# A change to a kernel

A Trainium2 kernel in raw Bass. Each change is traced through the code before it is run; then its result is given, and at the end why.

## The inputs

From the reference program:

~~~python
D_MODEL = 1024
BATCH = 1
SEQ = 256
DEPTH = 2
RET_HEADS = 4
RET_DK = 64
RET_DV = 64
RET_CHUNK = 128
ROPE_BASE = 10000.0
RWKV_HEADS = 6
RWKV_HEAD = 64
RWKV_W = RWKV_HEADS * RWKV_HEAD
DECAY_LORA = 64
AAA_LORA = 64
GATE_LORA = 128
RWKV_GN_EPS = 64e-5
GLA_HEADS = 4
GLA_DK = 48
GLA_DV = 96
GLA_GATE_LORA = 16
GLA_GATE_NORMALIZER = 16.0
GLA_CHUNK = 64
D_MIX = RET_HEADS * RET_DV + RWKV_W + GLA_HEADS * GLA_DV
PEER_HEADS = 8
PEER_NKEYS = 128
PEER_NEXPERTS = PEER_NKEYS * PEER_NKEYS
PEER_QDIM = 256
PEER_QHALF = PEER_QDIM // 2
PEER_TOPK = 16
PEER_BLOCK = 128
NORM_EPS = 1e-6
HEAD_NORM_EPS = 1e-5
RET_SIZES = (RET_HEADS * RET_DK, RET_HEADS * RET_DK, RET_HEADS * RET_DV, RET_HEADS * RET_DV)
RWKV_SIZES = (RWKV_W, RWKV_W, RWKV_W, DECAY_LORA, AAA_LORA, GATE_LORA)
GLA_SIZES = (GLA_HEADS * GLA_DK, GLA_HEADS * GLA_DK, GLA_HEADS * GLA_DV, GLA_GATE_LORA, GLA_HEADS * GLA_DV)
GROUP_SIZES = (sum(RET_SIZES), sum(RWKV_SIZES), sum(GLA_SIZES))
def setup_inputs(seed: int = 0) -> dict:
    key = jax.random.key(seed)
    ks = iter(jax.random.split(key, 32))
    nrm = lambda shape, scale: jax.random.normal(next(ks), shape, jnp.float32) * scale
    L = DEPTH
    return {
        "x": nrm((BATCH, SEQ, D_MODEL), 1.0),
        "norm_mix": 1.0 + nrm((L, D_MODEL), 0.02),
        "norm_ffn": 1.0 + nrm((L, D_MODEL), 0.02),
        "norm_final": 1.0 + nrm((D_MODEL,), 0.02),
        "w_in": nrm((L, D_MODEL, D_IN), D_MODEL ** -0.5),
        "w_out": nrm((L, D_MIX, D_MODEL), D_MIX ** -0.5),
        "rwkv_mu": jax.random.uniform(next(ks), (L, sum(RWKV_SIZES)), jnp.float32),
        "rwkv_w_up": nrm((L, DECAY_LORA, RWKV_W), 0.5 * DECAY_LORA ** -0.5),
        "rwkv_w_bias": jax.random.uniform(next(ks), (L, RWKV_W), jnp.float32, -6.0, 1.0),
        "rwkv_a_up": nrm((L, AAA_LORA, RWKV_W), AAA_LORA ** -0.5),
        "rwkv_a_bias": nrm((L, RWKV_W), 0.5),
        "rwkv_g_up": nrm((L, GATE_LORA, RWKV_W), GATE_LORA ** -0.5),
        "rwkv_k_k": 0.85 + nrm((L, RWKV_W), 0.1),
        "rwkv_k_a": 1.0 + nrm((L, RWKV_W), 0.1),
        "rwkv_r_k": nrm((L, RWKV_HEADS, RWKV_HEAD), 0.1),
        "rwkv_ln_w": 1.0 + nrm((L, RWKV_W), 0.02),
        "rwkv_ln_b": nrm((L, RWKV_W), 0.02),
        "gla_gk_up": nrm((L, GLA_GATE_LORA, GLA_HEADS * GLA_DK), GLA_GATE_LORA ** -0.5),
        "gla_gk_bias": nrm((L, GLA_HEADS * GLA_DK), 0.5),
        "gla_norm_w": 1.0 + nrm((L, GLA_HEADS * GLA_DV), 0.02),
        "peer_w_q": nrm((L, D_MODEL, PEER_HEADS * PEER_QDIM), D_MODEL ** -0.5),
        "peer_sub_keys": nrm((L, PEER_HEADS, 2, PEER_NKEYS, PEER_QHALF), PEER_QHALF ** -0.5),
        "peer_u": nrm((L, PEER_NEXPERTS, D_MODEL), D_MODEL ** -0.5),
        "peer_v": nrm((L, PEER_NEXPERTS, D_MODEL), PEER_TOPK ** -0.5),
    }
def setup_inputs(seed=0):
    import zlib
    import numpy as np
    out = dict(_drawn_inputs(seed))
    spreads = {}
    factors = {'norm_final': 9.046,
     'rwkv_ln_w': 2.903,
     'rwkv_ln_b': 3.049,
     'gla_norm_w': 2.971,
     'norm_ffn': 3.118}
    for name, (base, spread) in spreads.items():
        noise = np.random.default_rng([zlib.crc32(name.encode()), seed]).standard_normal(out[name].shape)
        drawn = base * np.exp(spread * noise) if base else spread * noise
        out[name] = __import__('jax').numpy.asarray(drawn.astype(out[name].dtype))
    for name, factor in factors.items():
        out[name] = (out[name] * factor).astype(out[name].dtype)
    return out
~~~

## The kernel

This version passes the check below. Parts that the changes do not touch are left out, as marked.

~~~python
from contextlib import ExitStack
import numpy as np
import concourse.bass as bass
from concourse import mybir
F32 = mybir.dt.float32
F32R = mybir.dt.float32r
U32 = mybir.dt.uint32
I32 = mybir.dt.int32
ALU = mybir.AluOpType
ACT = mybir.ActivationFunctionType
AX = mybir.AxisListType
P = 128
S = 256
NT = S // P
D = 1024
DC = D // P
# ... lines 17 to 22 left out
N_IN = 15
N_CH = 8
N_OUT = 4
OUT_CHUNKS = [0, 1, 5, 6, 7, 2, 3, 4]
N_EARLY = 5
PH, TOPK, NKEYS = 8, 16, 128
NEG = -3.0e38
N_BODY, POOL_BODIES, EXP_BODY, GATE_BODY, SEL_BODY = 32, 9, 10, 11, 14
KEY_LOAD = N_IN + N_OUT
N_RING = KEY_LOAD + 1 + PH
# ... lines 33 to 38 stand in the diff
NC = sum(CAND_ROWS)
C_MIX, C_FFN, C_MU, C_WB, C_AB, C_KK, C_KA, C_RK, C_GB = 0, 8, 16, 27, 30, 33, 36, 39, 42
N_COLS = 44
W_WA, W_G, W_GK = 0, 384, 768
N_SMALL = 1024
K_ID, K_IOTA = 0, 128
N_CONST = 256
LEVELS = [1, 2, 4, 8, 16, 32, 64]
X_MASK2 = 0
X_LOW = 256
# ... lines 49 to 55 left out
def trunk(nc, x_in, w_in, w_out, cols, small, rows, norm_final, w_q, keys, u_t, v_t, const, xconst, out):
    with ExitStack() as ctx:
# ... lines 58 to 65 left out
        X = sb("x_res", [P, NT, D])
        HT = sb("h_t", [P, DC, S])
        HTH = sb("h_t_hi", [P, DC, S], F32R)
        HTL = sb("h_t_lo", [P, DC, S], F32R)
# ... lines 70 to 74 left out
        KONST = sb("const_sb", [P, N_CONST])
        COLS = sb("cols_sb", [P, N_COLS])
        IDXQ = sb("idx_quads", [P, S // 4, 8])
        GATET = sb("gate_t", [P, S])
        NEGI1 = sb("neg_i1", [P, S])
        NEGATE = sb("neg_gate", [P, S])
        HOTX = sb("hot_extra", [P, 1024])
        STAT = sb("stat", [P, 96])
# ... lines 83 to 85 left out
        PS = ctx.enter_context(nc.psum_tensor("ps", [P, 8, 512], F32))
        ident = KONST[:, K_ID:K_ID + 128]
        iota = KONST[:, K_IOTA:K_IOTA + 128]
# ... lines 89 to 95 left out
        HN = big(NT * D).rearrange("p (t d) -> p t d", t=NT)
# ... lines 97 to 136 left out
        OT = HT
        used[0] = 0
        QT = big(16 * S).rearrange("p (b n) -> p b n", b=16)
        HNF = big(NT * D).rearrange("p (t d) -> p t d", t=NT)
        KEYS = big(16 * P).rearrange("p (b n) -> p b n", b=16)
        used[0] = 4 * (SEL_BODY + 1) * S
# ... lines 143 to 154 left out
        HOT = [v.rearrange("p (m n) -> p m n", m=8) for v in (ht_flat[:, 0:1024], ht_flat[:, 1024:2048], HOTX[:, :])]
# ... lines 156 to 161 left out
        ring_free, keys_copied = sem("ring_free"), sem("keys_copied")
        sumsq_ready, rms_ready, rstd_ready = sem("sumsq_ready"), sem("rms_ready"), sem("rstd_ready")
# ... lines 164 to 179 left out
        var_ready, sd_ready = sem("var_ready"), sem("sd_ready")
# ... lines 181 to 187 left out
        mix_ready, rwkv_ready = sem("mix_ready"), sem("rwkv_ready")
        ot_done, ot_out = sem("ot_done"), sem("ot_out")
        res_done, res_out = sem("res_done"), sem("res_out")
# ... lines 191 to 199 left out
        hot_eq, hot_gate, hot_pool, quad_done, quad_out = (sem(n) for n in ("hot_eq", "hot_gate", "hot_pool", "quad_done", "quad_out"))
# ... lines 201 to 208 left out
        def freed(n):
# ... lines 210 to 215 left out
            return ring_free, WHOLE.index(n) + 1
# ... lines 217 to 223 left out
        def _(sp):
# ... lines 225 to 228 left out
            sp.dma_start(X[:, :, :], x_in.rearrange("a (t p) d -> p (a t) d", p=P)).then_inc(const_landed, 16)
            sp.dma_start(KONST[:, :], const).then_inc(const_landed, 16)
            first_loads(0)
            with sp.Fori(0, L) as l:
# ... lines 233 to 235 left out
                src = ([w_in[l, g] for g in range(N_IN)] + [w_out[l, g] for g in range(N_OUT)] + [keys[l]]
# ... lines 237 to 243 left out
                with sp.Fori(1, POOL_BODIES + 1) as j:
# ... lines 245 to 247 left out
                with sp.Fori(1, N_BODY - POOL_BODIES) as j:
# ... lines 249 to 257 left out
                with sp.Fori(1, 32) as j:
# ... lines 259 to 268 left out
                sp.sem_inc(go, 1)
# ... lines 270 to 275 left out
        def _(pe):
            pe.wait_ge(const_landed, 32)
            def turn_h(src, k):
                for t in range(NT):
                    pe.wait_ge(h_ready, NT * k + t + 1)
                    for c in range(DC):
# ... lines 282 to 284 left out
            def split_products(i, lo, done, bank):
                for m in range(4):
# ... lines 287 to 290 left out
                    for c in range(4):
# ... lines 292 to 294 left out
                        mm = pe.matmul(o, w_lo_m[:, c, :], HTH[:, d, :], start=False, stop=d == DC - 1)
                    mm.then_inc(w_done, 1)
            def group(g):
# ... lines 298 to 308 left out
                wb = RING[:, g % 2, :].rearrange("p (b c n) -> p b c n", b=2, c=DC)
                w = RING[:, g % 2, :].rearrange("p (c n) -> p c n", c=DC)
                for b in range(2):
                    o = PS[:, g % 4, b * 256:(b + 1) * 256]
                    for c in range(DC):
                        if g < N_CH:
                            mm = pe.matmul(o, wb[:, b, c, :], HT[:, c, :], start=c == 0, stop=c == DC - 1)
                        else:
                            mm = pe.matmul(o, HT[:, c, b * P:(b + 1) * P], w[:, c, :], start=c == 0, stop=c == DC - 1)
                mm.then_inc(proj_done, 1)
                pe.wait_ge(proj_done, WHOLE.index(g) + 1)
                pe.sem_inc(ring_free, 1)
# ... lines 321 to 358 left out
            def units():
# ... lines 360 to 372 left out
                pe.wait_ge(proj_out, N_IN)
# ... lines 374 to 387 left out
            def invert():
                pe.wait_ge(mrow_out, 4 + 3)
                pe.wait_ge(bk_out, 2)
                for n, b in enumerate(LEVELS[1:]):
# ... lines 392 to 396 left out
                            mm = pe.matmul(PS[:, 2 * k + h // 4, (h % 4) * P:(h % 4 + 1) * P], MASKED[:, u, 0, :], TI[:, u, :],
                                           start=True, stop=True)
                        mm.then_inc(y_done, 1)
                    for k in range(NT):
                        pe.wait_ge(y_out, 2 * n + k + 1)
                        for h in range(NH):
                            u = k * NH + h
                            first = Y[:, u, :].rearrange("p (q a b) -> p q a b", a=2, b=b)[:, :, 0, :]
                            second = TT[:, u, :].rearrange("p (q a b) -> p q a b", a=2, b=b)[:, :, 1, :]
                            pe.matmul(PS[:, 4 + 2 * k, h * 64:(h + 1) * 64], TT[:, u, :], first, start=True, stop=True)
# ... lines 407 to 412 stand in the diff
                        pe.wait_ge(state_out, 1)
                        pe.wait_ge(chunk_o_out, 1)
                    for h in range(NH):
                        c, r = h // 2, slice(64 * (h % 2), 64 * (h % 2) + 64)
                        o, v = PS[:, 4 * (h % 2), c * 64:(c + 1) * 64], VTOK[:, k, h * 64:(h + 1) * 64]
                        mm = pe.matmul(o, MASKED[:, k * NH + h, 2, :], v, start=True, stop=k == 0)
# ... lines 419 to 429 stand in the diff
                        o = PS[:, 2 + 3 * (h % 2), c * 64:(c + 1) * 64]
                        pe.matmul(o, MASKED[:, k * NH + h, 1, :], XU[:, 1, h * 64:(h + 1) * 64], start=True, stop=False)
                        mm = pe.matmul(o, MASKED[:, k * NH + h, 3, :], VTOK[:, k, h * 64:(h + 1) * 64], start=False, stop=k == 0)
                        if k:
                            mm = pe.matmul(o, AR[r, c, k, 1, :], STATE[r, c, :], start=False, stop=True)
                    mm.then_inc(chunk_o, 1)
                    if k == 0:
                        for h in range(NH):
                            r = slice(64 * (h % 2), 64 * (h % 2) + 64)
                            o, hc = PS[r, 3, (h // 2) * 64:(h // 2 + 1) * 64], slice(h * 64, (h + 1) * 64)
# ... lines 440 to 445 stand in the diff
                    pe.wait_ge(rot_ready, t + 1)
                    for b in range(4):
                        mm = pe.transpose(PS[:, 6 + t, b * P:(b + 1) * P],
                                          ROT[:, t, 2 * b:2 * b + 2, :, :], ident)
                    mm.then_inc(rot_done, 1)
            def scores(b, bank):
                for i in range(2):
                    r = slice(64 * i, 64 * i + 64)
                    pe.matmul(PS[:, bank + i, 0:256], QKT[r, 2 + b, 0:P], QKT[r, b, :], start=True, stop=True)
                    pe.matmul(PS[:, bank + i, 256:384], QKT[r, 2 + b, P:S], QKT[r, b, P:S], start=True, stop=True).then_inc(score_done, 1)
# ... lines 456 to 483 left out
            def gla_outputs():
                pe.wait_ge(proj_out, N_IN)
# ... lines 486 to 488 left out
                        v = [ZGLA[:, j, h * GDV:(h + 1) * GDV] for j in range(NT)]
                        if t == 0:
                            mm = pe.matmul(o, GACC[:, 0, h, :], v[0], start=True, stop=True)
                        else:
                            pe.matmul(o, GACC[:, 2, h, :], v[0], start=True, stop=False)
                            mm = pe.matmul(o, GACC[:, 1, h, :], v[1], start=False, stop=True)
                    mm.then_inc(gla_o, 1)
            def turn_out(first, last):
                for t in range(NT):
# ... lines 498 to 528 stand in the diff
                    n = kn + 1 + g
                    if g == 0:
                        pe.wait_ge(ht_ready, 8)
                        pe.wait_ge(res_out, 4)
                    if g >= 4:
                        pe.wait_ge(q_out, g - 3)
                    if g in Q_SPLIT:
                        if g == Q_SPLIT[0]:
                            pe.wait_ge(split_ready, 4)
                        split_products(SPLIT.index(n), w_lo_q, 4 * (SPLIT.index(n) - len(IN_SPLIT)), g % 4)
                        continue
                    pe.wait_ge(ring_landed[n % 2], 16 * (n // 2))
                    w = RING[:, n % 2, :].rearrange("p (b c n) -> p b c n", b=2, c=DC)
                    for b in range(2):
                        for c in range(DC):
                            mm = pe.matmul(PS[:, g % 4, b * 256:(b + 1) * 256], w[:, b, c, :], HT[:, c, :],
                                           start=c == 0, stop=c == DC - 1)
                    mm.then_inc(q_done, 1)
                    pe.wait_ge(q_done, 1)
                    pe.sem_inc(ring_free, 1)
# ... lines 549 to 564 left out
            def u_half(m, j, first, pool):
# ... lines 566 to 579 left out
                for c in range(4):
# ... lines 581 to 583 left out
                    mm = pe.matmul(o, w_lo[:, c, :], HTH[:, d, :], start=False, stop=d == DC - 1)
                mm.then_inc(u_done, 1)
            def quad(i, q, first):
# ... lines 587 to 590 left out
                for t in range(4):
                    mm = pe.matmul(PS[:, i, t * P:(t + 1) * P], HOT[i][:, 4 + t, :], HOT[i][:, t, :], start=True, stop=True)
                mm.then_inc(quad_done, 1)
            def v_half(m, j, first):
# ... lines 595 to 597 left out
                for t in range(NT):
# ... lines 599 to 601 left out
                    pe.matmul(o, a_hi_t, EH[:, m % 4, :], start=start, stop=False, skip_group_check=True)
                    pe.matmul(o, a_hi_t, EL[:, m % 4, :], start=False, stop=False, skip_group_check=True)
                    mm = pe.matmul(o, a_lo_t, EH[:, m % 4, :], start=False, stop=True, skip_group_check=True)
                mm.then_inc(v_done, 1)
            with pe.Fori(0, L) as l:
                turn_h(HN, 0)
# ... lines 608 to 652 left out
                turn_h(HNF, 1)
# ... lines 654 to 656 left out
                pe.sem_inc(passed, 1)
                with pe.Fori(1, POOL_BODIES) as j:
                    for m in range(8):
                        u_half(m, j, False, True)
                with pe.Fori(POOL_BODIES, SEL_BODY) as j:
# ... lines 662 to 664 left out
                with pe.Fori(SEL_BODY, N_BODY) as j:
# ... lines 666 to 670 left out
                with pe.Fori(1, 21) as q:
# ... lines 672 to 676 left out
                with pe.Fori(1, 32) as j:
                    for m in range(8):
                        v_half(m, j, False)
                pe.sem_inc(peer_done, 1)
                pe.wait_ge(v_done, 256)
                pe.sem_inc(arrived, 1)
                pe.wait_ge(go, l + 1)
        @block.scalar
        def _(act):
            act.wait_ge(const_landed, 32)
            steps = [0]
            def link(ins):
# ... lines 689 to 697 stand in the diff
            def evac_h(col, k):
                for c in range(DC):
                    if c % 4 == 0:
                        act.wait_ge(h_turned, 4 * k + c // 4 + 1)
                    ins = act.activation(HT[:, c, 0:P], PS[:, c // 4, (c % 4) * P:(c % 4 + 1) * P], ACT.Identity, scale=COLS[:, col + c:col + c + 1])
                    if c % 4 == 3:
                        ins.then_inc(ht_ready, 1)
            def w_split(i):
                n = SPLIT[i]
                if n == 1:
# ... lines 708 to 732 left out
            def keys_out():
                n = N_IN + N_OUT
                act.wait_ge(ring_landed[n % 2], 16 * (n // 2))
                link(act.copy(KEYS, RING[:, n % 2, :].rearrange("p (b n) -> p b n", b=16)))
                act.sem_inc(keys_copied, 1)
# ... lines 738 to 743 left out
                    act.wait_ge(u_done, 8 * j + m - 3)
                act.copy(EH[:, m % 4, :], RING[:, m // 4, (m % 4) * 512:(m % 4 + 1) * 512]).then_inc(u_hi, 1)
            def u_gelu(e, j):
                act.wait_ge(u_done, 8 * j + 2 * e + 2)
                act.activation(ACTS[:, 4 * j + e, :], PS[:, 4 + e % 2, 0:S], ACT.Gelu).then_inc(u_act, 1)
            def u_body(j, first):
                for m in range(8):
                    u_split(m, j, first)
                    if m == 1 and not first:
                        u_gelu(-1, j)
# ... lines 754 to 768 stand in the diff
            def v_split(m, j, first):
                if m % 4 == 0:
                    act.wait_ge(vring[m // 4], 16 * (j + 1))
                if first and m < 4:
                    if m == 0:
                        act.wait_ge(u_done, 256)
                else:
                    act.wait_ge(v_done, 8 * j + m - 3)
                act.copy(EH[:, m % 4, :], RING[:, m // 4, (m % 4) * 512:(m % 4 + 1) * 512]).then_inc(v_hi, 1)
            def a_split(e, j, first):
                if first and e < 2:
                    if e == 0:
                        act.wait_ge(quad_out, 64)
                else:
                    act.wait_ge(v_done, 8 * j + 2 * e - 2)
# ... lines 784 to 790 stand in the diff
                w_split(0)
                act.wait_ge(ht_ready, 4)
                act.copy(HTH[:, :, :], HT[:, :, :]).then_inc(split_ready, 1)
                for g in range(7):
                    evac_group(g)
                    if g + 1 < len(IN_SPLIT):
                        w_split(g + 1)
                act.wait_ge(mixed, 6)
                act.activation(FM[0:64, 0, :], FM[0:64, 0, :], ACT.Tanh).then_inc(tanh_ready, 1)
                act.activation(FM[:, 1, :], FM[:, 1, :], ACT.Sigmoid).then_inc(sig_ready, 1)
                act.wait_ge(gk_out, 1)
                link(act.activation(GE[:, 0, :, :], GB[:, :, :], ACT.Abs))
                link(act.activation(GE[:, 0, :, :], GE[:, 0, :, :], ACT.Exp, scale=-1.0))
# ... lines 804 to 812 left out
                for c in range(CT):
                    for k in range(NT):
                        n = 16 + 2 * (c * NT + k)
                        act.activation(E1[:, c, k, :], CUM[:, c, k, :], ACT.Exp, bias=STAT[:, n:n + 1])
                        act.activation(E2[:, c, k * P:(k + 1) * P], CUM[:, c, k, 1:129], ACT.Exp, scale=-1.0, bias=STAT[:, n + 1:n + 2])
                act.activation(STAT[:, 28:31], CUM[:, :, 1, 64], ACT.Exp).then_inc(exp_ready, 1)
                act.wait_ge(kkmax_ready, 1)
                act.activation(KKN[:, :, :], KKN[:, :, :], ACT.Sqrt).then_inc(kksqrt_ready, 1)
# ... lines 821 to 844 left out
                act.copy(HN[:, :, 0:256], PS[:, 4:6, 0:256]).then_inc(ret_o_out, 1)
# ... lines 846 to 849 left out
                for t in range(NT):
                    act.wait_ge(gla_o, t + 1)
                    act.copy(HN[:, t, 640:1024], PS[:, t, 0:384]).then_inc(gla_o_out, 1)
# ... lines 853 to 856 left out
                act.wait_ge(gla_o_out, 2)
                for t in range(NT):
                    for h in range(RH):
                        act.activation(RSQ[:, t, h * 64:(h + 1) * 64], HN[:, t, h * 64:(h + 1) * 64], ACT.Square, accum_out=STAT[:, 64 + 4 * t + h:65 + 4 * t + h])
                    for h in range(GH):
                        o = 640 + h * GDV
                        ins = act.activation(GSQ[:, t, o - 640:o - 640 + GDV], HN[:, t, o:o + GDV], ACT.Square, accum_out=STAT[:, 72 + 4 * t + h:73 + 4 * t + h])
                ins.then_inc(sq_ready, 1)
                act.wait_ge(proj_out, N_IN)
                act.activation(ZRET[:, :, 768:1024], ZRET[:, :, 768:1024], ACT.Silu).then_inc(silu_ready, 1)
# ... lines 867 to 883 stand in the diff
                act.wait_ge(ht_ready, 8)
                act.copy(HTH[:, :, :], HT[:, :, :]).then_inc(split_ready, 1)
                w_split(len(IN_SPLIT))
                for g in range(PH):
                    act.wait_ge(*q_group_done(g))
                    act.copy(QT[:, 2 * g:2 * g + 2, :], PS[:, g % 4, :].rearrange("p (b n) -> p b n", b=2)).then_inc(q_out, 1)
                    if g + 2 < PH:
                        w_split(len(IN_SPLIT) + g + 1)
                for t in range(NT):
                    for m in range(4):
                        act.wait_ge(sc_done, 4 * t + m + 1)
                        act.copy(SC[:, 16 * t + 4 * m:16 * t + 4 * m + 4, :], PS[:, 4 + m, :].rearrange("p (b n) -> p b n", b=4)).then_inc(sc_out, 1)
                u_body(0, True)
                act.sem_inc(passed, 1)
                with act.Fori(1, EXP_BODY) as j:
# ... lines 899 to 905 stand in the diff
                    act.wait_ge(sel_done, i + 1)
                    src = PS[:, i, 0:S]
                    if i == 0:
                        act.mul(NEGI1[:, :], src, -1.0)
                    if i == 2:
                        act.mul(NEGATE[:, :], src, -1.0)
                    if i < 2:
                        act.copy(pair[:, 1 - i], src.rearrange("p (q t) -> p q t", t=4)).then_inc(sel_out, 1)
                    else:
                        act.copy(GATET[:, :], src).then_inc(sel_out, 1)
                with act.Fori(SEL_BODY, N_BODY) as j:
                    u_body(j, False)
# ... lines 918 to 921 left out
                with act.Fori(1, 21) as q:
# ... lines 923 to 930 left out
                with act.Fori(1, 32) as j:
# ... lines 932 to 936 left out
                act.sem_inc(arrived, 1)
                act.wait_ge(go, l + 1)
            for t in range(NT):
                act.activation(YOUT[:, t, :], X[:, t, :], ACT.Square, accum_out=STAT[:, t:t + 1]).then_inc(final_ss, 1)
            act.wait_ge(final_ms, 1)
            act.activation(STAT[:, 2:4], STAT[:, 0:2], ACT.Sqrt).then_inc(final_rt, 1)
        @block.vector
        def _(dve):
# ... lines 945 to 950 left out
            def norm_rows(k, dst):
                dve.wait_ge(sumsq_ready, NT * (k + 1))
                a = 4 * k
                link(dve.tensor_scalar(STAT[:, a:a + 2], STAT[:, a:a + 2], 1.0 / D, NORM_EPS, ALU.mult, ALU.add))
                dve.sem_inc(rms_ready, 1)
                dve.wait_ge(rstd_ready, k + 1)
                link(dve.reciprocal(STAT[:, a:a + 2], STAT[:, a + 2:a + 4]))
                for t in range(NT):
                    dve.tensor_scalar(dst[:, t, :], X[:, t, :], STAT[:, a + t:a + t + 1], None, ALU.mult).then_inc(h_ready, 1)
            def evac_h(col, k):
                for c in range(DC):
# ... lines 962 to 973 left out
            def mix(g):
# ... lines 975 to 984 left out
                dve.sem_inc(mixed, 1)
            def col(n, c):
                return COLS[:, n + c:n + c + 1]
            def rwkv_prep():
# ... lines 989 to 998 left out
                for c in range(CT):
                    for k in range(NT):
                        ins = dve.tensor_tensor_scan(CUM[:, c, k, 1:129], XC[:, X_ONES:X_ONES + 1].broadcast_to([P, P]), E2[:, c, k * P:(k + 1) * P], 0.0, ALU.mult, ALU.add)
                link(ins)
                for c in range(CT):
                    for k in range(NT):
                        n = 16 + 2 * (c * NT + k)
                        dve.tensor_scalar(STAT[:, n:n + 1], CUM[:, c, k, 64:65], -1.0, None, ALU.mult)
                        ins = dve.tensor_copy(STAT[:, n + 1:n + 2], CUM[:, c, k, 64:65])
                link(ins)
                dve.sem_inc(cum_ready, 1)
# ... lines 1010 to 1016 left out
                dve.sem_inc(kkmax_ready, 1)
# ... lines 1018 to 1020 left out
                dve.sem_inc(rk_ready, 1)
# ... lines 1022 to 1033 left out
                link(dve.tensor_tensor(STAT[:, 28:31], STAT[:, 28:31], E1[:, :, 0, 128], ALU.mult))
                dve.sem_inc(ab_ready, 1)
            def gla_gates():
# ... lines 1037 to 1040 left out
                dve.sem_inc(gk_out, 1)
# ... lines 1042 to 1044 left out
                for b in range(2):
                    ins = dve.tensor_tensor_scan(GB[:, b, :], XC[:, X_ONES:X_ONES + 1].broadcast_to([P, S]), GX[:, 0, b, :], 0.0, ALU.mult, ALU.add)
                ins.then_inc(gcum_ready, 1)
            def rwkv_units():
                mask2 = XC[:, X_MASK2:X_MASK2 + 256].unsqueeze(1).broadcast_to([P, 2, 256])
# ... lines 1050 to 1053 left out
                low1 = XC[:, X_LOW:X_LOW + P].unsqueeze(1).broadcast_to([P, 4, P])
                up1 = XC[:, X_UP:X_UP + P].unsqueeze(1).broadcast_to([P, 12, P])
                id12 = ident.unsqueeze(1).broadcast_to([P, 12, P])
                ti_pairs = TI.rearrange("p (e r) n -> p r e n", r=2)
                for m in range(4):
                    n, e0, r = (4, 0, m) if m < 2 else (2, 4, m - 2)
                    dve.wait_ge(mrow_done, m + 1)
                    dve.tensor_tensor(ti_pairs[:, r, e0:e0 + n, :], PS[:, 2 * r + e0 // 4, 0:n * P].rearrange("p (u n) -> p u n", u=n), low1[:, 0:n, :],
                                      ALU.mult).then_inc(mrow_out, 1)
                dve.wait_ge(unit_out, 12)
                dve.wait_ge(mrow_out, 4)
                dve.tensor_tensor(TI[:, :, :], TI[:, :, :], id12, ALU.add).then_inc(mrow_out, 1)
                dve.tensor_tensor(TT[:, :, :], MASKED[:, :, 0, :], up1, ALU.mult).then_inc(mrow_out, 1)
# ... lines 1067 to 1077 stand in the diff
                    for k in range(NT):
                        dve.wait_ge(y_done, 2 * n + k + 1)
                        u0 = k * NH
                        dve.tensor_tensor(Y[:, u0:u0 + NH, :], PS[:, 2 * k:2 * k + 2, :].rearrange("p a n -> p (a n)")[:, 0:768].rearrange("p (u n) -> p u n", u=NH),
                                          low.unsqueeze(1).broadcast_to([P, NH, P]), ALU.mult).then_inc(y_out, 1)
                    for k in range(NT):
                        dve.wait_ge(z_done, 2 * n + k + 1)
                        u0 = k * NH
                        for i, dst in enumerate((TI, TT)):
                            z = PS[:, 4 + 2 * k + i, 0:384]
                            if b < 64:
                                half = dst[:, u0:u0 + NH, :].rearrange("p u (q a b) -> p (u q) a b", a=2, b=b)[:, :, i, :]
                                zz = z.rearrange("p (m b) -> p m b", b=b)
                            else:
                                half = dst[:, u0:u0 + NH, 64 * i:64 * i + 64]
# ... lines 1093 to 1095 left out
            def rwkv_chunks():
                for k in range(NT):
# ... lines 1098 to 1103 left out
                    if k == 0:
                        dve.wait_ge(state_done, 1)
                        dve.tensor_tensor(STATE[:, :, :], PS[:, 3, 0:192].rearrange("p (c n) -> p c n", c=CT),
                                          STAT[:, 28:31].unsqueeze(2).broadcast_to([P, CT, 64]), ALU.mult).then_inc(state_out, 1)
                    dve.wait_ge(chunk_o, k + 1)
                    for r in range(2):
                        ins = dve.tensor_copy(HN[:, k, 256:640].rearrange("p (c r n) -> p r c n", c=CT, r=2)[:, r], PS[:, 2 + 3 * r, 0:192].rearrange("p (c n) -> p c n", c=CT))
                    ins.then_inc(chunk_o_out, 1)
            def rwkv_out():
                dve.wait_ge(chunk_o_out, 2)
                O = HN[:, :, 256:640]
                for t in range(NT):
                    ins = dve.tensor_reduce(STAT[:, 32 + 6 * t:38 + 6 * t], O[:, t, :].rearrange("p (h n) -> p h n", h=NH), AX.X, ALU.add)
                link(ins)
                link(dve.tensor_scalar(STAT[:, 32:44], STAT[:, 32:44], 1.0 / 64, None, ALU.mult))
                for t in range(NT):
                    o = O[:, t, :].rearrange("p (h n) -> p h n", h=NH)
                    ins = dve.tensor_tensor(o, o, STAT[:, 32 + 6 * t:38 + 6 * t].unsqueeze(2).broadcast_to([P, NH, 64]), ALU.subtract)
                link(ins)
                link(dve.tensor_tensor(XB[:, :, :], O, O, ALU.mult))
                link(dve.tensor_reduce(STAT[:, 32:44], XB[:, :, :].rearrange("p t (h n) -> p (t h) n", h=NH), AX.X, ALU.add))
                link(dve.tensor_scalar(STAT[:, 32:44], STAT[:, 32:44], 1.0 / 64, GN_EPS, ALU.mult, ALU.add))
                dve.sem_inc(var_ready, 1)
                dve.wait_ge(sd_ready, 1)
                link(dve.reciprocal(STAT[:, 44:56], STAT[:, 44:56]))
                for t in range(NT):
                    o = O[:, t, :].rearrange("p (h n) -> p h n", h=NH)
                    link(dve.tensor_tensor(o, o, STAT[:, 44 + 6 * t:50 + 6 * t].unsqueeze(2).broadcast_to([P, NH, 64]), ALU.mult))
                    link(dve.tensor_tensor(O[:, t, :], O[:, t, :], ROWS[:, 0:384], ALU.mult))
                    link(dve.tensor_tensor(O[:, t, :], O[:, t, :], ROWS[:, 384:768], ALU.add))
                    link(dve.tensor_tensor(XB[:, t, :].rearrange("p (h n) -> p h n", h=NH), VTOK[:, t, :].rearrange("p (h n) -> p h n", h=NH),
                                           GG[:, t, 384:390].unsqueeze(2).broadcast_to([P, NH, 64]), ALU.mult))
                    link(dve.tensor_tensor(O[:, t, :], O[:, t, :], XB[:, t, :], ALU.add))
                    link(dve.tensor_tensor(O[:, t, :], O[:, t, :], GG[:, t, 0:384], ALU.mult))
            def rotate():
                dve.wait_ge(proj_out, 10)
                for t in range(NT):
                    z = ZRET[:, t, 0:512].rearrange("p (g h c) -> p g h c", g=8, h=2)
                    rope = XC[:, X_ROPE + 64 * t:X_ROPE + 64 * (t + 1)].rearrange("p (a c) -> p a c", a=2)
                    cos, sin = (rope[:, a, :].unsqueeze(1).broadcast_to([P, 8, 32]) for a in range(2))
# ... lines 1144 to 1150 left out
                    dve.sem_inc(rot_ready, 1)
# ... lines 1152 to 1160 left out
            def level(n, bank):
# ... lines 1162 to 1164 left out
                for r in range(2):
                    if n < 8:
                        mask = masks[n].bitcast(U32).unsqueeze(1).unsqueeze(1).broadcast_to([P, NT, 2, P])
# ... lines 1168 to 1171 left out
            def topk():
# ... lines 1173 to 1192 left out
                for i in range(8):
                    n = CAND_ROWS[i]
                    dve.tensor_tensor(CAND[:, :, o:o + n], v[:, :, 0, i:i + 1].broadcast_to([P, 16, n]), v[:, :, 1, 0:n], ALU.add)
                    dve.scalar_tensor_tensor(CIDX[:, :, o:o + n], x[:, :, 0, i:i + 1].broadcast_to([P, 16, n]), float(NKEYS), x[:, :, 1, 0:n], ALU.mult, ALU.add)
                    o += n
                dve.tensor_tensor(CAND[:, :, o:o + 8], v[:, :, 0, 8:16], v[:, :, 1, 0:1].broadcast_to([P, 16, 8]), ALU.add)
                link(dve.scalar_tensor_tensor(CIDX[:, :, o:o + 8], x[:, :, 0, 8:16], float(NKEYS), x[:, :, 1, 0:1].broadcast_to([P, 16, 8]), ALU.mult, ALU.add))
# ... lines 1200 to 1212 left out
                link(dve.tensor_tensor(GATE[:, :, :], TOPV[:, :, :], TOPV[:, :, 0:1].broadcast_to([P, 16, 16]), ALU.subtract))
                dve.sem_inc(gdiff_ready, 1)
                link(dve.tensor_copy(POSF[:, :, :], POS[:, :, :].bitcast(U32)))
                cpos = iota[:, 0:NC].unsqueeze(1).broadcast_to([P, 16, NC])
                for u in range(16):
                    e = EQ[:, u % 2, :, :]
                    link(dve.tensor_tensor(e, POSF[:, u, :].unsqueeze(2).broadcast_to([P, 16, NC]), cpos, ALU.is_equal))
                    link(dve.tensor_tensor(e, e, CIDX[:, u, :].unsqueeze(1).broadcast_to([P, 16, NC]), ALU.mult))
                    ins = dve.tensor_reduce(EIDX[:, u, :], e, AX.X, ALU.add)
# ... lines 1222 to 1227 left out
            def gates():
                dve.wait_ge(gexp_ready, 1)
                link(dve.tensor_reduce(STAT[:, 16:32], GATE[:, :, :], AX.X, ALU.add))
                link(dve.reciprocal(STAT[:, 32:48], STAT[:, 16:32]))
                link(dve.tensor_tensor(GATE[:, :, :], GATE[:, :, :], STAT[:, 32:48].unsqueeze(2).broadcast_to([P, 16, 16]), ALU.mult))
                dve.sem_inc(sel_ready, 1)
            def u_lows(m, j):
                dve.wait_ge(u_hi, 8 * j + m + 1)
                dve.tensor_tensor(EL[:, m % 4, :], RING[:, m // 4, (m % 4) * 512:(m % 4 + 1) * 512], EH[:, m % 4, :].bitcast(F32), ALU.subtract).then_inc(u_lo, 1)
            def v_lows(m, j):
                dve.wait_ge(v_hi, 8 * j + m + 1)
                dve.tensor_tensor(EL[:, m % 4, :], RING[:, m // 4, (m % 4) * 512:(m % 4 + 1) * 512], EH[:, m % 4, :].bitcast(F32), ALU.subtract).then_inc(v_lo, 1)
            def a_lows(e, j):
# ... lines 1241 to 1250 stand in the diff
                dve.tensor_tensor(a, a, PS[:, i, :].rearrange("p (t e) -> p e t", t=4), ALU.mult).then_inc(quad_out, 1)
            with dve.Fori(0, L) as l:
                steps[0] = 0
                norm_rows(0, HN)
                dve.wait_ge(first_landed, 48 * l + 48)
                evac_h(C_MIX, 0)
                h_lows(1)
                for g in range(6):
                    mix(g)
                rwkv_prep()
# ... lines 1261 to 1264 left out
                decayed(0, 4)
                level(2, 6)
                level(3, 4)
                decayed(1, 6)
                level(4, 4)
                level(5, 6)
                level(6, 6)
                level(7, 4)
                level(8, 6)
                rwkv_units()
# ... lines 1275 to 1282 stand in the diff
                dve.wait_ge(res_out, 4)
                norm_rows(1, HNF)
                evac_h(C_FFN, 1)
                h_lows(3)
                for i in range(len(IN_SPLIT), len(SPLIT)):
                    w_lows(i)
                topk()
                dve.sem_inc(passed, 1)
                with dve.Fori(POOL_BODIES, GATE_BODY) as j:
                    for m in range(8):
                        u_lows(m, j)
                gates()
                with dve.Fori(GATE_BODY, N_BODY) as j:
# ... lines 1296 to 1302 left out
                with dve.Fori(1, 21) as q:
# ... lines 1304 to 1313 left out
                with dve.Fori(1, 32) as j:
# ... lines 1315 to 1319 left out
                for t in range(NT):
                    for f in range(2):
                        xs = X[:, t, f * 512:(f + 1) * 512]
                        link(dve.tensor_tensor(xs, xs, PS[:, 2 * t + f, :], ALU.add))
                dve.sem_inc(peer_out, 1)
                dve.sem_inc(arrived, 1)
                dve.wait_ge(go, l + 1)
            dve.wait_ge(final_ss, NT)
            dve.tensor_scalar(STAT[:, 0:2], STAT[:, 0:2], 1.0 / D, NORM_EPS, ALU.mult, ALU.add).then_inc(final_ms, 1)
            dve.wait_ge(final_rt, 1)
            dve.reciprocal(STAT[:, 0:2], STAT[:, 2:4]).then_inc(final_ms, 1)
            dve.wait_ge(final_ms, 2)
            dve.wait_ge(final_row, 16)
            for t in range(NT):
                dve.scalar_tensor_tensor(YOUT[:, t, :], X[:, t, :], STAT[:, t:t + 1], FROW, ALU.mult, ALU.mult).then_inc(y_ready, 1)
        @block.gpsimd
        def _(pool):
# ... lines 1337 to 1347 left out
            def level_gates(n):
                b = 2 ** (n - 1)
                B, E = blocks(GB[:, :, :], n), blocks(GE[:, n % 2, :, :], n)
                ref = B[:, :, 0, b - 1:b].broadcast_to([P, S // b, b])
                pool.tensor_tensor(E[:, :, 0, :], ref, B[:, :, 0, :], ALU.subtract)
                pool.tensor_tensor(E[:, :, 1, :], B[:, :, 1, :], ref, ALU.subtract).then_inc(gd_ready, 1)
            def level_operand(n):
# ... lines 1355 to 1360 left out
                pool.sem_inc(gx_ready, 1)
            def finish_heads(dst, heads, w, at, gate):
                for t in range(NT):
                    d = dst[:, t, :].rearrange("p (h n) -> p h n", h=heads)
                    link(pool.tensor_tensor(d, d, STAT[:, at + heads * t:at + heads * (t + 1)].unsqueeze(2).broadcast_to([P, heads, w]), ALU.mult))
                link(pool.tensor_tensor(dst, dst, gate, ALU.mult))
            def last_row(i, q, first):
                if not first:
                    pool.wait_ge(quad_done, q - 2)
                pool.tensor_copy(PQ[:, i, 0:1], IDXQ[:, bass.ds(q, 1), 7])
                pool.tensor_copy(PQ[:, i, 1:2], GATET[:, bass.ds(4 * q + 3, 1)]).then_inc(pool_copied, 1)
                pool.wait_ge(pool_copied, q + 1)
                pool.sem_inc(pool_seen, 1)
                pool.tensor_scalar(HOT[i][:, 7, :], iota, PQ[:, i, 0:1], PQ[:, i, 1:2], ALU.is_equal, ALU.mult).then_inc(hot_pool, 1)
            with pool.Fori(0, L) as l:
# ... lines 1376 to 1390 left out
                finish_heads(HN[:, :, 0:256], RH, RDK, 80, ZRET[:, :, 768:1024])
                pool.sem_inc(mix_ready, 1)
                finish_heads(HN[:, :, 640:1024], GH, GDV, 88, ZGLA[:, :, 384:768])
                for t in range(NT):
                    link(pool.tensor_tensor(HN[:, t, 640:1024], HN[:, t, 640:1024], ROWS[:, 768:1152], ALU.mult))
                pool.sem_inc(mix_ready, 1)
                for m in range(8):
                    u_lows(m, 0)
                pool.sem_inc(passed, 1)
                with pool.Fori(1, POOL_BODIES) as j:
# ... lines 1401 to 1406 left out
                with pool.Fori(1, 21) as q:
# ... lines 1408 to 1410 left out
                pool.sem_inc(arrived, 1)
# ... lines 1412 to 1439 left out
def lay_out(a):
    f = np.float32
    def chunked(w):
        g = w.shape[2] // GC
        return np.ascontiguousarray(w.reshape(L, DC, P, g, GC).transpose(0, 3, 2, 1, 4)).reshape(L, g, P, DC * GC)
    def by_channels(w):
        return np.ascontiguousarray(w.reshape(L, -1, P, DC, 2, P).transpose(0, 1, 2, 4, 3, 5)).reshape(L, -1, P, DC * GC)
# ... lines 1447 to 1457 left out
    w_out = a["w_out"].reshape(L, DC, P, D)[:, OUT_CHUNKS].reshape(L, N_OUT, 2, P, D)
    w_out = np.ascontiguousarray(w_out.transpose(0, 1, 3, 2, 4)).reshape(L, N_OUT, P, 2 * D)
# ... lines 1460 to 1473 left out
    u_t = a["peer_u"].reshape(L, P, 64, 2, DC, P).transpose(0, 2, 5, 3, 4, 1)
# ... lines 1475 to 1489 left out
~~~

## The check

Each version is built for the chip and then run in the instruction-level simulator with its race detector on. The run must end, and the outputs must be finite and agree with the reference within bounds. A version can fail by a data race, a semaphore race, a deadlock, NaN or inf, wrong values, a read of memory that it has not written, or a refusal by the build. The simulator fills memory that was never written with NaN and refuses most reads of bytes that still belong to an earlier tile. The race detector takes semaphore waits and drains, with what follows from them, as order. Queue order serves between TensorE's matmuls and transposes, except in the row-tile case below; on another engine it does not order a compute instruction's write after an earlier compute instruction's read, whatever the distance. It also counts as data races, when nothing orders them, two engines on one PSUM bank and 32-partition quadrant, reads included; two matmuls from different row tiles of one tiling mode into one bank and quadrant; and two Pool instructions in which different Q7 cores both read or both write the same 16 partitions, the cores being counted from each operand's start partition. A wait on an engine's compute instruction covers its earlier compute instructions. Most reads of SBUF or PSUM bytes last written under another tensor's name are refused, padding included.

## Change 1, to the kernel above

~~~diff
--- before.py
+++ after.py
@@ -33,6 +33,7 @@
 IN_SPLIT, Q_SPLIT = range(1, 7), range(1, PH)
 SPLIT = [*IN_SPLIT, *(KEY_LOAD + 1 + g for g in Q_SPLIT)]
 WHOLE = [n for n in range(N_RING) if n not in SPLIT and n != KEY_LOAD]
+N_EQ = [5, 5, 6]
 LOG_DECAY_SCALE = -float(np.exp(-0.5))
 NORM_EPS, HEAD_EPS, GN_EPS = 1e-6, 1e-5, 64e-5
 CAND_ROWS = [TOPK // (i + 1) for i in range(TOPK)]
@@ -407,6 +408,9 @@
                             mm = pe.matmul(PS[:, 5 + 2 * k, h * 64:(h + 1) * 64], Y[:, u, :], second, start=True, stop=True)
                         mm.then_inc(z_done, 1)
             def chunks():
+                pe.wait_ge(mix_ready, 2)
+                turn_out(0, N_EARLY)
+                pe.wait_ge(ot_out, 2)
                 pe.wait_ge(z_out, 2 * 6)
                 for k in range(NT):
                     if k:
@@ -419,11 +423,13 @@
                         if k:
                             mm = pe.matmul(o, AR[r, c, k, 0, :], STATE[r, c, :], start=False, stop=True)
                     mm.then_inc(chunk_x, 1)
+                    out_product(2 * k, 1, 0)
                     pe.wait_ge(chunk_x_out, k + 1)
                     for h in range(NH):
                         mm = pe.matmul(PS[:, 1, h * 64:(h + 1) * 64], TT[:, k * NH + h, :], XU[:, 0, h * 64:(h + 1) * 64],
                                        start=True, stop=True)
                     mm.then_inc(chunk_u, 1)
+                    out_product(2 * k, 1, 1)
                     pe.wait_ge(chunk_u_out, k + 1)
                     for h in range(NH):
                         c, r = h // 2, slice(64 * (h % 2), 64 * (h % 2) + 64)
@@ -440,6 +446,8 @@
                             pe.matmul(o, BTOK[:, hc], XU[:, 1, hc], start=True, stop=False)
                             mm = pe.matmul(o, KTOK[:, hc], VTOK[:, 0, hc], start=False, stop=True)
                         mm.then_inc(state_done, 1)
+                    for f in range(2):
+                        out_product(2 * k + 1, 1, f)
             def turn_qk():
                 pe.wait_ge(gg_out, 2)
                 for t in range(NT):
@@ -498,31 +506,38 @@
                     for i, c in enumerate(OUT_CHUNKS[first:last]):
                         mm = pe.transpose(PS[:, 2 * t + i // 4, (i % 4) * P:(i % 4 + 1) * P], HN[:, t, c * P:(c + 1) * P], ident)
                     mm.then_inc(ot_done, 1)
-            def out_chunk(i):
-                g = i // 2
-                n = N_IN + g
+            def out_product(i, t, f):
+                n = N_IN + i // 2
                 pe.wait_ge(ring_landed[n % 2], 16 * (n // 2))
                 w = RING[:, n % 2, :].rearrange("p (c n) -> p c n", c=2)
-                for t in range(NT):
-                    for f in range(2):
-                        mm = pe.matmul(PS[:, 4 + 2 * t + f, :], OT[:, i, t * P:(t + 1) * P], w[:, i % 2, f * 512:(f + 1) * 512],
-                                       start=i == 0, stop=i == DC - 1, skip_group_check=True)
-                if i % 2:
-                    mm.then_inc(res_done, 1)
-                    pe.wait_ge(res_done, g + 1)
-                    pe.sem_inc(ring_free, 1)
+                return pe.matmul(PS[:, 4 + 2 * t + f, :], OT[:, i, t * P:(t + 1) * P], w[:, i % 2, f * 512:(f + 1) * 512],
+                                 start=i == 0, stop=i == DC - 1, skip_group_check=True)
+            def out_group_used(g):
+                pe.wait_ge(res_done, g + 1)
+                pe.sem_inc(ring_free, 1)
             def project_out():
                 pe.wait_ge(chunk_o_out, 2)
-                pe.wait_ge(mix_ready, 2)
-                turn_out(0, N_EARLY)
-                pe.wait_ge(ot_out, 2)
                 for i in range(N_EARLY):
-                    out_chunk(i)
+                    for t in range(NT if i >= 4 else 1):
+                        for f in range(2):
+                            mm = out_product(i, t, f)
+                    if i in (1, 3):
+                        mm.then_inc(res_done, 1)
+                        out_group_used(i // 2)
                 pe.wait_ge(rwkv_ready, 1)
                 turn_out(N_EARLY, DC)
                 pe.wait_ge(ot_out, 4)
                 for i in range(N_EARLY, DC):
-                    out_chunk(i)
+                    for t in range(NT):
+                        for f in range(2):
+                            mm = out_product(i, t, f)
+                        if i == DC - 1:
+                            mm.then_inc(res_done, 1)
+                    if i == 5:
+                        mm.then_inc(res_done, 1)
+                        out_group_used(2)
+                pe.wait_ge(res_done, 5)
+                pe.sem_inc(ring_free, 1)
             def queries():
                 kn = N_IN + N_OUT
                 for g in range(PH):
@@ -689,9 +704,8 @@
                 steps[0] += 1
                 ins.then_inc(act_step, 1)
                 act.wait_ge(act_step, steps[0])
-            def sumsq(k, dst):
-                for t in range(NT):
-                    act.activation(dst[:, t, :], X[:, t, :], ACT.Square, accum_out=STAT[:, 4 * k + t:4 * k + t + 1]).then_inc(sumsq_ready, 1)
+            def sumsq_tile(k, dst, t):
+                act.activation(dst[:, t, :], X[:, t, :], ACT.Square, accum_out=STAT[:, 4 * k + t:4 * k + t + 1]).then_inc(sumsq_ready, 1)
             def root(k):
                 act.wait_ge(rms_ready, k + 1)
                 act.activation(STAT[:, 4 * k + 2:4 * k + 4], STAT[:, 4 * k:4 * k + 2], ACT.Sqrt).then_inc(rstd_ready, 1)
@@ -754,15 +768,17 @@
                     if m >= 3 and m % 2:
                         u_gelu(m // 2 - 1, j)
             def gate_rows(i, q, first):
+                own = range(N_EQ[i] - 4, 3)
                 if not first:
                     act.wait_ge(quad_done, q - 2)
-                for t in (1, 2):
+                for t in own:
                     ins = act.activation(HOT[i][:, 4 + t, :], iota, ACT.Abs, bias=NEGI1[:, bass.ds(4 * q + t, 1)])
                 ins.then_inc(hot_dist, 1)
                 act.wait_ge(hot_eq, q + 1)
-                act.activation(HOT[i][:, 4, :], HOT[i][:, 4, :], ACT.Identity, scale=GATET[:, bass.ds(4 * q, 1)])
+                for t in range(own[0]):
+                    act.activation(HOT[i][:, 4 + t, :], HOT[i][:, 4 + t, :], ACT.Identity, scale=GATET[:, bass.ds(4 * q + t, 1)])
                 act.wait_ge(hot_dist, q + 1)
-                for t in (1, 2):
+                for t in own:
                     ins = act.activation(HOT[i][:, 4 + t, :], HOT[i][:, 4 + t, :], ACT.Relu, bias=GATET[:, bass.ds(4 * q + t, 1)],
                                          scale=NEGATE[:, bass.ds(4 * q + t, 1)])
                 ins.then_inc(hot_gate, 1)
@@ -784,7 +800,8 @@
                 act.copy(AH[:, e % 2, :], ACTS[:, 4 * j + e, :]).then_inc(a_hi, 1)
             with act.Fori(0, L) as l:
                 steps[0] = 0
-                sumsq(0, HN)
+                for t in range(NT):
+                    sumsq_tile(0, HN, t)
                 root(0)
                 act.wait_ge(first_landed, 48 * l + 48)
                 evac_h(C_MIX, 0)
@@ -867,17 +884,18 @@
                 act.activation(ZGLA[:, :, 384:768], ZGLA[:, :, 384:768], ACT.Silu).then_inc(silu_ready, 1)
                 act.wait_ge(hvar_ready, 1)
                 act.activation(STAT[:, 80:96], STAT[:, 64:80], ACT.Sqrt).then_inc(hsd_ready, 1)
-                act.wait_ge(var_ready, 1)
-                act.activation(STAT[:, 44:56], STAT[:, 32:44], ACT.Sqrt).then_inc(sd_ready, 1)
                 for t in range(NT):
                     act.wait_ge(ot_done, t + 1)
                     act.copy(OT[:, 0:4, t * P:(t + 1) * P], PS[:, 2 * t, :].rearrange("p (c n) -> p c n", c=4))
                     act.copy(OT[:, 4, t * P:(t + 1) * P], PS[:, 2 * t + 1, 0:P]).then_inc(ot_out, 1)
+                act.wait_ge(var_ready, 1)
+                act.activation(STAT[:, 44:56], STAT[:, 32:44], ACT.Sqrt).then_inc(sd_ready, 1)
                 for t in range(NT):
                     act.wait_ge(ot_done, NT + t + 1)
                     act.copy(OT[:, N_EARLY:DC, t * P:(t + 1) * P], PS[:, 2 * t, 0:384].rearrange("p (c n) -> p c n", c=3)).then_inc(ot_out, 1)
-                act.wait_ge(res_out, 4)
-                sumsq(1, HNF)
+                for t in range(NT):
+                    act.wait_ge(res_out, 2 * t + 2)
+                    sumsq_tile(1, HNF, t)
                 root(1)
                 keys_out()
                 evac_h(C_FFN, 1)
@@ -899,7 +917,8 @@
                     u_body(j, False)
                 act.wait_ge(gdiff_ready, 1)
                 act.activation(GATE[:, :, :], GATE[:, :, :], ACT.Exp).then_inc(gexp_ready, 1)
-                with act.Fori(EXP_BODY, SEL_BODY) as j:
+                u_body(EXP_BODY, False)
+                with act.Fori(EXP_BODY + 1, SEL_BODY) as j:
                     u_body(j, False)
                 pair = IDXQ[:, :, :].rearrange("p q (m t) -> p m q t", m=2)
                 for i in range(3):
@@ -1067,11 +1086,11 @@
                 dve.wait_ge(mrow_out, 6)
                 dve.tensor_tensor(TT[:, :, :], TT[:, :, :], id12, ALU.add).then_inc(mrow_out, 1)
                 for n, b in enumerate(LEVELS[1:]):
-                    if n == 3:
+                    if n == 0:
                         dve.wait_ge(sq_ready, 1)
                         dve.tensor_scalar(STAT[:, 64:72], STAT[:, 64:72], 1.0 / RDK, HEAD_EPS, ALU.mult, ALU.add)
                         dve.tensor_scalar(STAT[:, 72:80], STAT[:, 72:80], 1.0 / GDV, HEAD_EPS, ALU.mult, ALU.add).then_inc(hvar_ready, 1)
-                    if n == 4:
+                    if n == 1:
                         dve.wait_ge(hsd_ready, 1)
                         dve.reciprocal(STAT[:, 80:96], STAT[:, 80:96]).then_inc(hrstd_ready, 1)
                     low = XC[:, X_LOW + P * (n + 1):X_LOW + P * (n + 2)]
@@ -1241,10 +1260,11 @@
                 dve.wait_ge(a_hi, 4 * j + e + 1)
                 dve.tensor_tensor(AL[:, e % 2, :], ACTS[:, 4 * j + e, :], AH[:, e % 2, :].bitcast(F32), ALU.subtract).then_inc(a_lo, 1)
             def hots(i, q, first):
+                n = N_EQ[i]
                 if not first:
                     dve.wait_ge(quad_done, q - 2)
-                dve.tensor_tensor(HOT[i][:, 0:5, :], iota.unsqueeze(1).broadcast_to([P, 5, P]),
-                                  IDXQ[:, bass.ds(q, 1), 0:5].rearrange("p a m -> p (a m)").unsqueeze(2).broadcast_to([P, 5, P]), ALU.is_equal).then_inc(hot_eq, 1)
+                dve.tensor_tensor(HOT[i][:, 0:n, :], iota.unsqueeze(1).broadcast_to([P, n, P]),
+                                  IDXQ[:, bass.ds(q, 1), 0:n].rearrange("p a m -> p (a m)").unsqueeze(2).broadcast_to([P, n, P]), ALU.is_equal).then_inc(hot_eq, 1)
             def gated(i, q):
                 dve.wait_ge(quad_done, q + 1)
                 a = ACTS[:, :, bass.ds(4 * q, 4)]
@@ -1275,8 +1295,8 @@
                 rwkv_chunks()
                 rwkv_out()
                 dve.sem_inc(rwkv_ready, 1)
-                dve.wait_ge(res_done, N_OUT)
-                for t in range(NT):
+                for t in range(NT):
+                    dve.wait_ge(res_done, N_OUT + t)
                     for f in range(2):
                         xs = X[:, t, f * 512:(f + 1) * 512]
                         dve.tensor_tensor(xs, xs, PS[:, 4 + 2 * t + f, :], ALU.add).then_inc(res_out, 1)
~~~

### Trace

1. Hunks in order.
 - `N_EQ = [5, 5, 6]` is a new constant.
 - `chunks()`: early `turn_out(0, N_EARLY)` (banks 0-3), waits on `mix_ready` and `ot_out`, and `out_product(i, 1, f)` calls (banks 6 and 7) between the chunk products.
 - `out_chunk` becomes `out_product` plus `out_group_used`; `project_out` is reordered and `res_done` ends at 5.
 - `sumsq` becomes `sumsq_tile`, used per tile.
 - `gate_rows` and `hots`: rows of `HOT[i]` divided by `N_EQ`.
 - ACT: OT copies precede the `var_ready` wait; sumsq waits on `res_out` 2, then 4.
 - `u_body(EXP_BODY, False)` is peeled.
 - DVE: head statistics move from n 3/4 to n 0/1; the residual waits on `N_OUT + t`.

2. `N_EQ` and ranges. For 5, `own = range(1, 3)`, the old (1, 2); `range(own[0])` is t=0. For 6, `own = range(2, 3)`, with t=0,1 scaled by `GATET`. DVE writes HOT rows 0..5 from `IDXQ` columns 0..5, column 5 being the t=1 entry of the second half. ACT writes row 6 and Pool row 7, so all eight rows have one producer. Could ACT scale row 5 before DVE writes it? `act.wait_ge(hot_eq, q + 1)` stands before the loop. Reuse of row 5 by DVE sits behind `quad_done, q - 2`. `hot_dist` and `hot_gate` still rise once each, on t=2. The final Relu's `hot_gate` covers the earlier Identities.

3. Does `pe.wait_ge(mix_ready, 2)` at the head of `chunks` form a cycle? Pool's mix needs `hrstd_ready`, now at DVE n=1. `hsd_ready` comes from ACT after `hvar_ready`, now at n=0, which waits `sq_ready`. ACT raises that after `gla_o_out` 2, hence PE's `gla_outputs`. The PE call order is left out, but the passing version waited for `sq_ready` at n=3, inside the span served by `invert`. The printed `invert` holds no GLA product, so those products must precede it. ACT's visible instructions from `gla_o_out` through `hsd_ready` wait on nothing later than n=0. At n=0 DVE waits `sq_ready`, computes, and goes on to `y_done`; PE can continue at every level. Lines 853-856 and Pool's 1376-1390 are left out and not guessed at.

4. Next, PE waits `ot_out` 2 before the chunks. ACT formerly waited `var_ready` first, and `var_ready` comes after the chunks on DVE. That would be a cycle. The hunk puts both OT copies before `act.wait_ge(var_ready, 1)`, so ACT only needs `ot_done` 1 and 2. Then sqrt gives `sd_ready`, DVE finishes `rwkv_ready`, PE turns the rest, and ACT waits `ot_done` 3 and 4. Closed by that order.

5. Banks of the early turn. The inversion's Y products use banks 0-3, read by DVE. Before its last z products PE has waited `y_out` up to 2·5+1+1 = 12, so all Y reads are finished before `turn_out` writes 0-3. DVE may still be reading z in 4-7, disjoint from ACT's OT reads. Chunk x in bank 0 and chunk u in bank 1 come after `ot_out` 2. Banks 2 and 3 have the same cover.

6. Data of the early turn. `OUT_CHUNKS[0:5]` is 0,1,5,6,7: HN columns 0-255 and 640-1023. DVE's `chunk_o` copies write 256-639, disjoint. Pool's two `mix_ready` increments follow its writes of the two outer parts. OT is HT; its printed readers are projections, whose completion lies behind `proj_out` N_IN on ACT. The split copies and lows precede those products too.

7. Banks 6 and 7 while chunks run. Chunk x uses 0 and 4, u uses 1, o uses 2 and 5, state uses 3. Thus no chunk product or DVE read touches 6 or 7. The last z read there is covered by `z_out` 12, waited before any product. For k=0: i=0,f=0 with start in bank 6, i=0,f=1 with start in bank 7, then i=1 for both. For k=1: i=2, then i=3. Each start comes once per bank and first; clearing acts on that bank only, as the PSUM page of the Trainium skill states. i=4 to 7 for t=1 then accumulate, with stop at 7. Interleaved groups lie in other banks, and the new products pass `skip_group_check=True`.

8. For t=0, i=0 to 3 start in banks 4 and 5 within `project_out`. Bank 5 was read by DVE for `chunk_o`; `chunk_o_out` 2 is waited. Bank 4 was read before `chunk_x_out`, waited in both chunks. At i=4 `range(NT)` runs both tiles. Each (i, t, f) is computed exactly once: 4·2 early for t=1, 4·2 for t=0, then 4·4.

9. Ring. i=0,1 use n=15, slot 1, count 112; i=2,3 use n=16, slot 0, count 128. Does k=1 need a release of n=15 that has not happened? n=16 reuses the slot of 14, already released by projection. n=17 needs 15, released by `out_group_used(0)` after i=1,t=0; n=18 needs 16, released after i=3. i=4 comes after the first of those. `res_done` goes 1, 2, 3 (i=5), 4 (i=7,t=0), 5 (i=7,t=1). The last release waits for 5, so slot 0 is not overwritten early. SP's own issuing code is left out, but the release order is unchanged.

10. Residual. DVE at t=0 waits `res_done` 4, whose increment is on bank 5's last matmul and covers bank 4. PE then writes 6 and 7, so no shared bank. At t=1 it waits 5. `res_out` becomes 2, then 4. ACT squares tile 0 of X while DVE updates tile 1, which is disjoint. Its HNF tile 0 write may overlap PE's final t=1 product, but that reads OT and RING. The late HN transposes finished before. `norm_rows(1)` still waits for both sums, and `queries` for `res_out` 4.

11. Statistics. STAT 64:80 is filled before `sq_ready`, scaled before `hvar_ready`, rooted into 80:96 before `hsd_ready`, inverted before `hrstd_ready`. RWKV statistics use 32:56. Moving them earlier meets no printed writer.

12. The peeled body has j=10, then the loop covers 11..13: the same bodies. `u_body(0, True)` already uses an integer j; `u_gelu(-1, 10)` addresses ACTS row 39 and waits `u_done` 80, reached by PE's body 9. Operands stay on engines with legal access; no new buffer is created.

13. The riskiest access is the early accumulation in banks 6 and 7, closed by `pe.wait_ge(z_out, 2 * 6)`; the riskiest wait is `ot_out` before the chunks, closed by ACT's moved `var_ready`. Residual doubt is in hidden aliases of HT and hidden Pool waits. The forecast is a pass.

Verdict before the run: it passes the check (chance of passing: 87 in 100).

### Result

The version passed the check.

## Why change 1 passed

A near version deadlocked:

~~~text
DeadlockException: Deadlock detected!
simulate(): machine quiescent with 37 timeline(s) still parked — deadlock:
  core 0 I-1484: parked on SemWait { wait: SyncWait { sync_type: semaphore, id: 180, ant_name: Some("ot_out"), wait_mode: sem_ge_imm, wait_value: Some(2), wait_reg: None }, receive_overhead_ns: 12 }
  core 0 I-3086: parked on SemWait { wait: SyncWait { sync_type: semaphore, id: 151, ant_name: Some("var_ready"), wait_mode: sem_ge_imm, wait_value: Some(1), wait_reg: None }, receive_overhead_ns: 8 }
[cut]
~~~

From that version to this one:

~~~diff
--- before.py
+++ after.py
@@ -885,10 +885,10 @@
                 act.wait_ge(hvar_ready, 1)
                 act.activation(STAT[:, 80:96], STAT[:, 64:80], ACT.Sqrt).then_inc(hsd_ready, 1)
-                act.wait_ge(var_ready, 1)
-                act.activation(STAT[:, 44:56], STAT[:, 32:44], ACT.Sqrt).then_inc(sd_ready, 1)
                 for t in range(NT):
                     act.wait_ge(ot_done, t + 1)
                     act.copy(OT[:, 0:4, t * P:(t + 1) * P], PS[:, 2 * t, :].rearrange("p (c n) -> p c n", c=4))
                     act.copy(OT[:, 4, t * P:(t + 1) * P], PS[:, 2 * t + 1, 0:P]).then_inc(ot_out, 1)
+                act.wait_ge(var_ready, 1)
+                act.activation(STAT[:, 44:56], STAT[:, 32:44], ACT.Sqrt).then_inc(sd_ready, 1)
                 for t in range(NT):
                     act.wait_ge(ot_done, NT + t + 1)
@@ -1297,5 +1297,5 @@
                 dve.sem_inc(rwkv_ready, 1)
                 for t in range(NT):
-                    dve.wait_ge(res_done, N_OUT - 1 + t)
+                    dve.wait_ge(res_done, N_OUT + t)
                     for f in range(2):
                         xs = X[:, t, f * 512:(f + 1) * 512]
~~~

`chunks()` on TensorE now begins with `turn_out(0, N_EARLY)` and `pe.wait_ge(ot_out, 2)`, ahead of every chunk product. The two `ot_out` increments come from ScalarE's OT copies, so ScalarE must reach those copies without needing any chunk result.

It does. After `hsd_ready` it waits only for `ot_done` 1 and 2, which the early transposes raise. `act.wait_ge(var_ready, 1)` follows the copies. VectorE raises `var_ready` in `rwkv_out`, after `dve.wait_ge(chunk_o_out, 2)`, so after both chunks.

The near version had the `var_ready` wait first, and its message shows both ends of that cycle: I-1484 parked on `ot_out` at 2 and I-3086 parked on `var_ready` at 1. The message names no engines, but the printed code places these waits on TensorE and ScalarE. TensorE held back the chunks, VectorE could not finish the variance, and ScalarE never made the copies. The other line that differs, VectorE's `res_done` wait, is one lower in the near version. A lower threshold cannot park a stream, so it has no part in this deadlock. It would be a separate fault, letting VectorE read each tile's banks before their last products.

The rule comes from the code: each engine runs its own stream in order, so a wait blocks the increments behind it in that stream. The early sums are kept apart by bank: they use 6 and 7, the chunks use 0 to 5, and `pe.wait_ge(z_out, 2 * 6)` covers the last inversion reads. The chip itself: not run.

The trace in hindsight. The forecast was right. Step 4 decided it: it named the cycle through `var_ready` and the moved copies that remove it, which is the near version's deadlock. Recounted: `y_out` reaches 2·5+1+1 = 12; the output products number 8 + 8 + 16 = 32; `res_done` ends at 5; the peeled body waits for `u_done` 80 and writes ACTS row 39.

Steps 3, 6, 8 and 9 lean partly on left-out lines: ScalarE's and Pool's hidden waits, the split copies and lows, the reader behind `chunk_x_out`, and the issuing of ring loads. In the simulator the pass settles these doubts and the hidden aliases of HT.

To carry over. When a wait for another engine's output is moved ahead of work in one stream, list every wait standing before the matching increment in the other engine's stream, and check that none depends on the work now held back.
